# A change to a kernel

A Trainium2 kernel in raw Bass. Each change is traced through the code before it is run; then its result is given, and at the end why.

## The inputs

From the reference program:

~~~python
D_MODEL = 1024
BATCH = 1
SEQ = 1024
DEPTH = 1
N_MEM = 256
EPS = 1e-5
NEG_INF = -1e30
H_A = 8
HD_A = 64
D_A = H_A * HD_A
WIN_DIL = ((128, 1), (512, 4), (2048, 16))
BLK = 128
D_B = D_MODEL - D_A
S5_CH = 16
S5_G = D_B // S5_CH
S5_P = 64
D_IN = 3 * D_A + D_B
NUM_BUCKETS = 32
REL_MAX_DIST = 2048
H_X = 4
HD_X = 128
D_X = H_X * HD_X
N_EXPERTS = 32
TOP_K = 4
D_FF = D_MODEL
SWIGLU_ALPHA = 1.702
SWIGLU_LIMIT = 7.0
MOE_BLOCK = 128
kernel_name = "hybrid_dilated_s5_moe_trunk"
_drawn_inputs = setup_inputs
def setup_inputs(seed: int = 0) -> dict:
    key = jax.random.key(seed)
    ks = iter(jax.random.split(key, 40))
    def nrm(shape, scale):
        return scale * jax.random.normal(next(ks), shape, jnp.float32)
    def gain(shape):
        return 1.0 + nrm(shape, 0.01)
    L = DEPTH
    n_idx = jnp.arange(S5_P, dtype=jnp.float32)
    return {
        "x": nrm((BATCH, SEQ, D_MODEL), 1.0),
        "mem": nrm((BATCH, N_MEM, D_MODEL), 1.0),
        "rel_bias": nrm((NUM_BUCKETS, H_A), 0.2),
        "norm_mix": gain((L, D_MODEL)),
        "w_in": nrm((L, D_MODEL, D_IN), D_MODEL ** -0.5),
        "s5_a_re": -0.5 + nrm((L, S5_G, S5_P), 0.01),
        "s5_a_im": math.pi * n_idx + nrm((L, S5_G, S5_P), 0.01),
        "s5_b_re": nrm((L, S5_G, S5_P, S5_CH), (2 * S5_CH) ** -0.5),
        "s5_b_im": nrm((L, S5_G, S5_P, S5_CH), (2 * S5_CH) ** -0.5),
        "s5_c_re": nrm((L, S5_G, S5_CH, S5_P), (2 * S5_P) ** -0.5),
        "s5_c_im": nrm((L, S5_G, S5_CH, S5_P), (2 * S5_P) ** -0.5),
        "s5_log_dt": jax.random.uniform(next(ks), (L, S5_G), jnp.float32,
                                        math.log(1e-3), math.log(1e-1)),
        "s5_d": nrm((L, D_B), 1.0),
        "w_glu": nrm((L, D_B, D_B), D_B ** -0.5),
        "b_glu": nrm((L, D_B), 0.01),
        "g_out_attn": gain((L, D_A)),
        "g_out_ssm": gain((L, D_B)),
        "w_out": nrm((L, D_MODEL, D_MODEL), D_MODEL ** -0.5),
        "norm_xattn": gain((L, D_MODEL)),
        "norm_mem": gain((L, D_MODEL)),
        "w_xq": nrm((L, D_MODEL, D_X), D_MODEL ** -0.5),
        "w_xkv": nrm((L, D_MODEL, 2 * D_X), D_MODEL ** -0.5),
        "w_xo": nrm((L, D_X, D_MODEL), D_X ** -0.5),
        "norm_moe": gain((L, D_MODEL)),
        "w_router": nrm((L, D_MODEL, N_EXPERTS), D_MODEL ** -0.5),
        "b_router": nrm((L, N_EXPERTS), 0.01),
        "w1": nrm((L, N_EXPERTS, D_MODEL, 2 * D_FF), D_MODEL ** -0.5),
        "b1": nrm((L, N_EXPERTS, 2 * D_FF), 0.01),
        "w2": nrm((L, N_EXPERTS, D_FF, D_MODEL), D_FF ** -0.5),
        "b2": nrm((L, N_EXPERTS, D_MODEL), 0.01),
        "norm_final": gain((D_MODEL,)),
    }
def setup_inputs(seed=0):
    import zlib
    import numpy as np
    out = dict(_drawn_inputs(seed))
    spreads = {}
    factors = {'s5_a_re': 64.0,
     'b_glu': 5.786,
     'g_out_attn': 3.736,
     'g_out_ssm': 3.739,
     'norm_xattn': 8.0,
     'norm_mem': 8.0,
     'b1': 64.0,
     'b2': 64.0,
     'norm_final': 30.762,
     'norm_moe': 8.0,
     'b_router': 8.0}
    for name, (base, spread) in spreads.items():
        noise = np.random.default_rng([zlib.crc32(name.encode()), seed]).standard_normal(out[name].shape)
        drawn = base * np.exp(spread * noise) if base else spread * noise
        out[name] = __import__('jax').numpy.asarray(drawn.astype(out[name].dtype))
    for name, factor in factors.items():
        out[name] = (out[name] * factor).astype(out[name].dtype)
    return out
~~~

## The kernel

This version passes the check below. Parts that the changes do not touch are left out, as marked.

~~~python
import math
from collections import namedtuple
from contextlib import ExitStack
import numpy as np
import concourse.bass as bass
from concourse import mybir
F32 = mybir.dt.float32
I32 = mybir.dt.int32
U32 = mybir.dt.uint32
ACT = mybir.ActivationFunctionType
ALU = mybir.AluOpType
AX = mybir.AxisListType
P = 128
E = 32
D = 1024
S = 1024
NB = S // P
KC = D // P
# ... lines 19 to 26 left out
CH = 16
G = D_B // CH
ST = 64
T = 8
J = S // T
N_MEM, H_X, HD_X = 256, 4, 128
TOPK, F = 4, 1024
LIMIT, ALPHA = 7.0, 1.702
# ... lines 35 to 46 stand in the diff
ONEHOT_ROWS = NUM_BUCKETS + 1
def shape_constants():
    r = np.arange(64) - 31
    near = [P * delta - 4 * r - (e - 3) for e in range(7) for delta in (1, 0)]
# ... lines 51 to 65 left out
        self.eng, self.sem, self.n = eng, sem, 0
# ... lines 67 to 72 left out
def memory(nc, ctx):
    m = {}
    def at(name, kib, shape, dt=F32):
        t = nc.alloc_sbuf_tensor_at(name, shape, dt, offset=BASE + int(kib * KB))
        m[name] = t
        return t
# ... lines 79 to 203 left out
    at("gate_l", 51, [P, WIN])
    places = [8 * i if i < 6 else 64 + 8 * (i - 6) for i in range(RING)]
    m["we"] = [at(f"we{i}", kib, [P, KC, WIN]) for i, kib in enumerate(places)]
    at("xT", 130, [P, KC, WIN])
    at("actT", 138, [P, KC, WIN])
    at("act", 146, [P, 2, 512])
# ... lines 210 to 215 stand in the diff
    at("need_any", 55, [1, 1], I32)
    at("held_f", 55.125, [1, E])
    at("mask", 55.25, [P, 2])
    at("gx", 55.28125, [P, 3, 2], I32)
    at("sx", 55.3125, [P, 3, 2], I32)
    at("gs", 55.34375, [P, 3, 2])
# ... lines 222 to 234 left out
    m["ps"] = ctx.enter_context(nc.psum_tensor("ps", [P, 8, 512], F32))
    m["w_in"] = [nc.alloc_semaphore(name=f"we_in{i}") for i in range(RING)]
# ... lines 237 to 239 left out
def root(nc, m, ch, col, width, n=1):
    cols = slice(col, col + n)
# ... lines 242 to 244 left out
def phase_abc(nc, block, m, a, sem):
    x_in = [sem(f"x_in{b}") for b in range(NB)]
    mem_in, par_in, c_in, b_in, gain_in, mix_in, bn_in, oh_in = (
        sem(n) for n in ("mem_in", "par_in", "c_in", "b_in", "gain_in", "mix_in", "bn_in", "oh_in"))
    wa_in = [sem(f"wa_in{i}") for i in range(6)]
    line_out, skewed, u_out, U_in, zero_ok, pad_out, k_out, m1_in = (
        sem(n) for n in ("line_out", "skewed", "u_out", "U_in", "zero_ok", "pad_out", "k_out", "m1_in"))
# ... lines 252 to 256 left out
        sem(n) for n in ("lam_ok", "lam_act", "lam_inv", "s5_step", "prep_ok", "tables_ok", "bt_ok", "cp_step"))
    scan_step, ones_row = sem("scan_step"), sem("ones_row")
    scored, maxed, exped, den_step, divided, probs_t, near_ok, far_t, far_ok, valued, squares, normed = (
        sem(n) for n in ("scored", "maxed", "exped", "den_step", "divided", "probs_t", "near_ok", "far_t", "far_ok", "valued", "squares", "normed"))
# ... lines 261 to 265 left out
    banks, at = [], {}
    def plan(name, who):
        at[name] = len(banks)
        banks.append(who)
    for half in range(2):
# ... lines 271 to 305 left out
    def first(b):
# ... lines 307 to 313 left out
    def _(sp):
        def rows_in(b):
# ... lines 316 to 411 left out
        for half in range(2):
# ... lines 413 to 499 left out
    def _(dve):
# ... lines 501 to 531 left out
        wide = [P, G, CH]
# ... lines 533 to 624 left out
        def divide(t):
            lo = first(tiles[t][1])
            dve.wait_ge(exped, 2 * t + 2)
            cols = slice(2 * (t % 4), 2 * (t % 4) + 2)
# ... lines 629 to 850 left out
    def _(pool):
# ... lines 852 to 928 left out
        for dst, half, part, sign in ((F12[up, 0], up, 0, 1.0), (F12[dn, 0], dn, 1, -1.0), (F12[up, 1], up, 1, -1.0),
                                      (F12[dn, 1], dn, 0, -1.0)):
            ch.link(ts(dst, Pw[half, :, part, :], sign, None, ALU.mult))
        for dst, half, part, sign in ((G12[up, 0], up, 0, 1.0), (G12[dn, 0], dn, 1, 1.0), (G12[up, 1], up, 1, -1.0),
                                      (G12[dn, 1], dn, 0, 1.0)):
            ch.link(ts(dst, Pw[half, 0:T, part, :], sign, None, ALU.mult))
        for part in range(2):
            ch.link(nc.gpsimd.tensor_copy(m.a8[:, part, :], Pw[:, T, 0, :]))
        for dst, half, sign in ((m.a8[up, 2], up, 1.0), (m.a8[dn, 2], dn, -1.0), (m.a8[up, 3], up, -1.0), (m.a8[dn, 3], dn, 1.0)):
            ch.link(ts(dst, Pw[half, T, 1, :], sign, None, ALU.mult))
        pool.sem_inc(tables_ok, 1)
        wide = [P, G, CH]
# ... lines 941 to 976 left out
def phase_d(nc, block, m, a, sem):
# ... lines 978 to 981 left out
        sem(n) for n in ("gelued", "sq_b", "sq_h", "rooted_d", "step_pool", "step_dve", "step_act"))
    summed = sem("summed")
    gated, scaled_b, h_ready, xn_ready, maxed_x, exped_x, px_ready, y_added = (
        sem(n) for n in ("gated", "scaled_b", "h_ready", "xn_ready", "maxed_x", "exped_x", "px_ready", "y_added"))
    groups, at = [], {}
    def plan(name, count, by):
        at[name] = len(groups)
        groups.extend(by if isinstance(by, list) else [by] * count)
    both = ["act", "dve"]
# ... lines 991 to 1025 left out
        half, k = divmod(i, 8)
# ... lines 1027 to 1052 left out
    def _(pe):
        count = [0]
# ... lines 1055 to 1105 left out
        for half in range(2):
# ... lines 1107 to 1147 left out
    def _(dve):
# ... lines 1149 to 1196 left out
        def softmax_front(blk):
            cols = slice(4 * (blk % 2), 4 * (blk % 2) + 4)
# ... lines 1199 to 1204 left out
        def softmax_back(blk):
            cols = slice(4 * (blk % 2), 4 * (blk % 2) + 4)
# ... lines 1207 to 1305 left out
def phase_e(nc, block, m, a, sem):
# ... lines 1307 to 1320 left out
    def _(sp):
        sp.dma_start(a.acc_dram[0:S].rearrange("(b p) d -> p b d", p=P), m.h[:]).then_inc(acc_out, 16)
        sp.dma_start(a.acc_dram[S:S + WIN].rearrange("(b p) d -> p b d", p=P), m.h[:, 0:WIN // P]).then_inc(acc_out, 16)
        for half in range(2):
            if half:
                sp.wait_ge(xn3, 4)
            sp.dma_start(a.xn_dram[512 * half:512 * half + 512].rearrange("(b p) d -> p b d", p=P), (m.xn, m.xnb)[half][:]).then_inc(xn_out, 16)
        sp.wait_ge(acc_out, 32)
        sp.wait_ge(xn_out, 32)
        sp.wait_ge(xn3, 4)
# ... lines 1331 to 1337 stand in the diff
    def _(act):
        act.dma_start(m.wr[:], a.w_router.rearrange("(k p) n -> p k n", p=P)).then_inc(wr_in, 16)
        act.dma_start(m.br[:], a.b_router.rearrange("(n a) -> n a", a=1)).then_inc(wr_in, 16)
        for i in range(0, 16, 2):
            half, k = divmod(i, 8)
# ... lines 1343 to 1347 left out
    def _(pe):
        for half in range(2):
# ... lines 1350 to 1361 left out
        for half in range(2):
# ... lines 1363 to 1375 left out
        nc.tensor.matmul(bank(RK + 1)[:, 0:NB * E], m.ones[:], mask, start=True, stop=True).then_inc(filled, 1)
# ... lines 1377 to 1381 left out
    def _(dve):
# ... lines 1383 to 1391 left out
        for half in range(2):
            dve.wait_ge(filled, LG + half + 1)
            v.tensor_scalar(m.logitT[:, half * 512:(half + 1) * 512], bank(LG + half)[0:E, :], m.br[:], None, ALU.add).then_inc(e_dve, 1)
# ... lines 1395 to 1466 left out
    def _(pool):
# ... lines 1468 to 1471 left out
        g.iota(m.iota_w[:], [[1, WIN]], base=0, channel_multiplier=0, allow_small_or_imprecise_dtypes=True).then_inc(consts, 1)
        g.iota(m.tok1[:], [[P, NB]], base=1, channel_multiplier=1, allow_small_or_imprecise_dtypes=True)
        g.iota(m.rev[:], [[-1, E]], base=E - 1, channel_multiplier=0, allow_small_or_imprecise_dtypes=True).then_inc(consts, 1)
        g.iota(m.at_row[:], [[P, NB]], base=0, channel_multiplier=1, allow_small_or_imprecise_dtypes=True).then_inc(consts, 1)
# ... lines 1476 to 1479 left out
        g.iota(m.dumpid[:], [[0, WIN // 2], [P, 2]], base=DUMP + 1, channel_multiplier=1, allow_small_or_imprecise_dtypes=True).then_inc(consts, 1)
# ... lines 1481 to 1483 left out
def piece_source(a, s, i, e):
    if SLOT_WIDTH[s] > P:
        if i < 8:
            lo = F * (i % 2) + WIN * (i // 2)
            src = a.w1[bass.ds(e, 1), :, lo:lo + WIN]
        else:
            lo = WIN * (i - 8)
            src = a.w2[bass.ds(e, 1), :, lo:lo + WIN]
        return src.rearrange("o (k p) n -> p (o k) n", p=P)
    if i < 8:
        c, part, half = i // 4, i // 2 % 2, i % 2
        src = a.w1[bass.ds(e, 1), 512 * half:512 * half + 512, F * part + 512 * c:F * part + 512 * c + 512]
    else:
        half, n = divmod(i - 8, 2)
# ... lines 1498 to 1521 stand in the diff
        sem(n) for n in ("l2_full", "l2_dve", "o_ready", "idx_ok", "col_ok", "init_f", "need_ok"))
    more = {n: sem("more_" + n) for n in ("idx", "in", "xt", "xc", "w", "row", "l1", "glu", "sig", "act", "at", "ac", "l2", "o", "out", "free", "seen")}
    groups, at = [], {}
    def plan(name, who):
        at[name] = len(groups)
        groups.append(who)
    def plan_x(s):
        for half in range(tiles_of[s]):
# ... lines 1530 to 1545 stand in the diff
        if groups[g] == "out":
            s, i = next(name[1:] for name in at if at[name] == g)
# ... lines 1548 to 1570 stand in the diff
            eng.wait_ge(l2_full, l2_before[s] + (2 * (i - 8) + 2 if wide[s] else i - 7))
    def out_ready(s, half):
# ... lines 1573 to 1603 stand in the diff
                    sp.reg_load(left, m.need[0:1, bass.ds(s * NB + w, 1)])
                    with sp.If(sp.snap(left, min_val=0, max_val=1) > 0):
                        e = sp.snap(reg, min_val=0, max_val=E - 1)
                        n = sp.snap(count, min_val=0, max_val=E * NB)
                        sp.wait_ge(more["free"], n + 1)
                        load_rows(sp, m, a, NARROW, e, more["row"])
                        for i in range(PIECES):
                            sp.dma_start(piece_view(m, NARROW, i), piece_source(a, NARROW, i, e)).then_inc(more["w"], 16)
                        sp.reg_add(count, count, 1)
                    sp.reg_mov(left, 0)
            sp.reg_mov(count, 0)
        sp.reg_mov(flag, 0)
    @block.gpsimd
# ... lines 1617 to 1627 stand in the diff
                    q = out_tile(s - 3, half)
                    pool.wait_ge(scattered[q % 2], 16 * (q // 2 + 1))
# ... lines 1630 to 1635 stand in the diff
            if wide[s]:
                g.tensor_copy(m.b1s[:, c, :], m.b1T[:, bass.ds(e * 16, 16)]).then_inc(col_ok, 1)
                g.tensor_copy(m.b2s[:, c, :], m.b2T[:, bass.ds(e * KC, KC)]).then_inc(col_ok, 1)
        def gather(s):
            for half in range(tiles_of[s]):
                q, rows = tile0[s] + half, P if half == 0 else rest[s]
# ... lines 1642 to 1647 stand in the diff
            for half in range(tiles_of[s]):
                q, rows = out_tile(s, half), P if half == 0 else rest[s]
                pool.wait_ge(o_ready, out_ready(s, half))
                if half == 0 and s:
                    before = out_tile(s - 1, tiles_of[s - 1] - 1)
# ... lines 1653 to 1673 stand in the diff
        pool.reg_load(flag, m.need_any[0:1, 0:1])
        with pool.If(pool.snap(flag, min_val=0, max_val=1) > 0):
            count, left = pool.alloc_register("count_pool"), pool.alloc_register("left_pool")
            pool.reg_mov(count, 0)
            with pool.Fori(0, E) as s:
                with pool.Fori(0, NB) as w:
                    pool.reg_load(left, m.need[0:1, bass.ds(s * NB + w, 1)])
                    with pool.If(pool.snap(left, min_val=0, max_val=1) > 0):
                        n = pool.snap(count, min_val=0, max_val=E * NB)
                        pool.wait_ge(more["idx"], n * 2 + 2)
                        pool.sem_inc(more["seen"], 1)
                        pool.indirect_dma_start(m.xg0[:], None, a.xn_dram, bass.IndirectOffsetOnAxis(m.gx[:, 0, 0:1], 0),
                                                bounds_check=last_token, oob_is_err=False).then_inc(more["in"], 16)
                        pool.wait_ge(more["o"], n * 2 + 2)
                        pool.sem_inc(more["seen"], 1)
                        pool.indirect_dma_start(a.acc_dram, bass.IndirectOffsetOnAxis(m.sx[:, 0, 0:1], 0), m.orow0[:], None,
                                                bounds_check=last_row, oob_is_err=True, compute_op=ALU.add).then_inc(more["out"], 16)
# ... lines 1691 to 1697 left out
    def _(pe):
# ... lines 1699 to 1703 left out
            emit(t_bank(n)).then_inc(t_full, 1)
            group[0] += 1
        def x_in(s):
# ... lines 1707 to 1712 stand in the diff
                            k = 4 * quarter + i
                            last = nc.tensor.transpose(out[:, P * i:P * i + P], xg[q % 2][:, k * P:(k + 1) * P], m.ident[:])
                        return last
                    put(emit)
        def rows_out(s, half):
            if half == 0:
                pe.wait_ge(l2_dve, l2_dve_before[s + 1])
# ... lines 1720 to 1724 left out
                put(emit)
        def x_ready(s):
            for half in range(tiles_of[s]):
# ... lines 1728 to 1755 stand in the diff
                    if c == 1 and part == 0:
# ... lines 1757 to 1779 stand in the diff
            elif s:
                pe.wait_ge(o_ready, o_before[s])
        def act_in(s, c):
            pe.wait_ge(acted, acts_before[s] + c + 1)
# ... lines 1784 to 1788 left out
        def broad(s):
            W = SLOT_WIDTH[s]
            x_ready(s)
            for j in range(JF):
                bank = m.ps[:, j % 4, :]
                if j >= 4:
                    pe.wait_ge(l1_free, free_before[s] + j - 3)
                elif j == 0 and s:
                    pe.wait_ge(l1_free, free_before[s])
                for part in range(2):
                    i = 2 * (j // 2) + part
                    if j % 2 == 0:
                        piece_ready(s, i)
                    view = piece_view(m, s, i)
                    for k in range(KC):
                        last = nc.tensor.matmul(bank[:, part * WIN:part * WIN + W], view[:, k, (j % 2) * P:(j % 2 + 1) * P], m.xT[:, k, 0:W],
                                                start=(k == 0), stop=(k == KC - 1))
# ... lines 1806 to 1812 stand in the diff
                if j % 2 == 0 and ks[0] == 0:
                    piece_ready(s, i)
                view = piece_view(m, s, i)
                for k in ks:
                    last = nc.tensor.matmul(m.ps[:, 4 + j % 2, 0:W], view[:, k, (j % 2) * P:(j % 2 + 1) * P], m.actT[:, k, 0:W],
                                            start=(k == 0), stop=(k == KC - 1))
                if ks[-1] == KC - 1:
                    last.then_inc(l2_full, 1)
            second_free(s)
            pe.wait_ge(acted, acts_before[s] + 3)
            second(0, range(6))
            second(1, range(6))
            pe.wait_ge(acted, acts_before[s] + 4)
            second(0, range(6, KC))
            second(1, range(6, KC))
# ... lines 1828 to 1836 stand in the diff
        pe.reg_load(flag, m.need_any[0:1, 0:1])
        with pe.If(pe.snap(flag, min_val=0, max_val=1) > 0):
            count, left = pe.alloc_register("count_pe"), pe.alloc_register("left_pe")
            pe.reg_mov(count, 0)
            with pe.Fori(0, E) as s:
                with pe.Fori(0, NB) as w:
                    pe.reg_load(left, m.need[0:1, bass.ds(s * NB + w, 1)])
                    with pe.If(pe.snap(left, min_val=0, max_val=1) > 0):
# ... lines 1845 to 1851 left out
                        pe.wait_ge(more["row"], n * 96 + 96)
                        pe.wait_ge(more["w"], n * 16 * PIECES + 16 * PIECES)
# ... lines 1854 to 1857 left out
                        for i in range(8):
                            c, part, half = i // 4, i // 2 % 2, i % 2
# ... lines 1860 to 1877 left out
                        pe.reg_add(count, count, 1)
                    pe.reg_mov(left, 0)
            pe.reg_mov(count, 0)
        pe.reg_mov(flag, 0)
    @block.vector
# ... lines 1883 to 1888 stand in the diff
        v.memset(m.crow[:], 0.0).then_inc(init_f, 1)
        def x_out(s):
            W = SLOT_WIDTH[s]
            for half in range(tiles_of[s]):
                g = at[("X", s, half, 0)]
                dve.wait_ge(t_full, g + 1)
                cols = P if half == 0 else rest[s]
# ... lines 1896 to 1903 left out
        def narrow(s):
            for c in range(2):
                sg, glu, lin = m.sg[:, c, :], m.glu[:, c, :], m.lin[:, c, :]
                if acts_before[s] + c > 1:
                    dve.wait_ge(acted, acts_before[s] + c - 1)
                dve.wait_ge(l1_full, l1_before[s] + 4 * c + 2)
                v.tensor_scalar(glu, m.ps[:, c, :], LIMIT, None, ALU.min).then_inc(glu_ok, 1)
                dve.wait_ge(l1_full, l1_before[s] + 4 * c + 4)
                v.tensor_scalar(lin, m.ps[:, 2 + c, :], LIMIT + 1, 1.0 - LIMIT, ALU.min, ALU.max).then_inc(l1_free, 1)
                dve.wait_ge(swished, acts_before[s] + c + 1)
# ... lines 1914 to 1918 left out
        def broad(s):
            C, col = SLOT_WIDTH[s], s % 3
            dve.wait_ge(col_ok, 2 * wide[:s + 1].count(True))
            def front(j):
                bank, b, i = m.ps[:, j % 4, :], (j // 2) % 2, j % 2
                if i == 0 and acts_before[s] + j // 2 > 1:
                    dve.wait_ge(acted, acts_before[s] + j // 2 - 1)
                dve.wait_ge(l1_full, l1_before[s] + j + 1)
                v.tensor_scalar(m.glu[:, b, i * WIN:i * WIN + C], bank[:, 0:C], m.b1s[:, col, j:j + 1], LIMIT, ALU.add, ALU.min).then_inc(glu_ok, 1)
                v.tensor_scalar(m.lin[:, b, i * WIN:i * WIN + C], bank[:, WIN:WIN + C], m.b1s[:, col, JF + j:JF + j + 1], LIMIT + 1, ALU.add, ALU.min).then_inc(l1_free, 1)
            def pair(t, b):
                return t[:, b, :].rearrange("p (i w) -> p i w", i=2)[:, :, 0:C]
            def back(p):
                b = p % 2
                sg, glu, lin = pair(m.sg, b), pair(m.glu, b), pair(m.lin, b)
                dve.wait_ge(swished, acts_before[s] + p + 1)
                link(v.tensor_tensor(sg, sg, glu, ALU.mult))
                v.scalar_tensor_tensor(out=m.actT[:, 2 * p:2 * p + 2, 0:C], in0=lin, scalar=1.0 - LIMIT, in1=sg, op0=ALU.max, op1=ALU.mult).then_inc(acted, 1)
# ... lines 1937 to 1943 left out
        def second(s, C, col):
            if s and wide[s - 1]:
                dve.wait_ge(t_full, at[("O", s - 1, 3)] + 1)
            for j in range(KC):
                dve.wait_ge(l2_full, l2_before[s] + j + 1)
                v.tensor_scalar(m.outT[:, j, 0:C], m.ps[:, 4 + j % 2, 0:C], m.b2s[:, col, j:j + 1], None, ALU.add).then_inc(l2_dve, 1)
        v.tensor_scalar(lin_bias, lin_bias, 1.0, None, ALU.add).then_inc(init_f, 1)
# ... lines 1951 to 1955 left out
        link(v.tensor_tensor(m.over[:], m.held_f[:].unsqueeze(2).to_broadcast([1, E, NB]), m.lim[:], ALU.is_gt))
        link(v.scalar_tensor_tensor(out=m.lim[:], in0=start, scalar=float(P), in1=width, op0=ALU.add, op1=ALU.is_gt))
        link(v.tensor_tensor(m.over[:], m.over[:], m.lim[:], ALU.mult))
# ... lines 1959 to 1973 stand in the diff
        dve.reg_load(flag, m.need_any[0:1, 0:1])
# ... lines 1975 to 1981 stand in the diff
                dve.reg_load(reg, m.slot_e[0:1, bass.ds(s, 1)])
                with dve.Fori(0, NB) as w:
                    dve.reg_load(left, m.need[0:1, bass.ds(s * NB + w, 1)])
                    with dve.If(dve.snap(left, min_val=0, max_val=1) > 0):
                        n = dve.snap(count, min_val=0, max_val=E * NB)
                        col = dve.snap(reg, min_val=0, max_val=E - 1) * NB + w
                        dve.wait_ge(more["free"], n + 1)
                        held, mv = m.mask[:, 0:1], m.mask[:, 1:2]
                        v.tensor_copy(m.gs[:, 0, 0:1], m.gate_l[:, bass.ds(col, 1)]).then_inc(more["glu"], 1)
                        v.tensor_tensor(held, m.at_row[:, bass.ds(w, 1)], m.widths[:, bass.ds(s, 1)], ALU.is_lt).then_inc(more["glu"], 1)
                        v.tensor_tensor(mv, m.dumpid[:, 0:1], m.idx_s[:, bass.ds(col, 1)], ALU.subtract).then_inc(more["glu"], 1)
# ... lines 1993 to 1996 left out
                        v.tensor_tensor(m.gx[:, 0, 0:1], held, m.idx_g[:, bass.ds(col, 1)], ALU.add).then_inc(more["idx"], 1)
                        v.tensor_tensor(m.sx[:, 0, 0:1], mv, m.idx_s[:, bass.ds(col, 1)], ALU.add).then_inc(more["idx"], 1)
# ... lines 1999 to 2003 left out
                        for c in range(2):
                            v.tensor_scalar(m.glu[:, c, :], m.ps[:, c, :], LIMIT, None, ALU.min).then_inc(more["glu"], 1)
# ... lines 2006 to 2019 left out
    def _(act):
        def x_out(s):
            for half in range(tiles_of[s]):
                g = at[("X", s, half, 1)]
                act.wait_ge(t_full, g + 1)
                cols = P if half == 0 else rest[s]
# ... lines 2026 to 2029 left out
        def rows_out(s, half):
            q, rows = out_tile(s, half), P if half == 0 else rest[s]
            if q >= 2:
                act.wait_ge(scattered[q % 2], 16 * (q // 2))
            act.wait_ge(idx_ok, 3 * s + 3)
            for quarter in range(2):
                g = at[("O", s, 2 * half + quarter)]
                act.wait_ge(t_full, g + 1)
                nc.scalar.activation(orow[q % 2][0:rows, quarter * 512:(quarter + 1) * 512], t_bank(g)[0:rows, :], ACT.Identity,
                                     scale=m.gs[0:rows, s % 3, half:half + 1]).then_inc(o_ready, 1)
        def swish(s, p, C):
            if acts_before[s] + p > 1:
                act.wait_ge(acted, acts_before[s] + p - 1)
            src, dst = m.glu[:, p % 2, :], m.sg[:, p % 2, :]
            if wide[s]:
                act.wait_ge(glu_ok, glu_before[s] + 2 * p + 2)
                src, dst = (t.rearrange("p (i w) -> p i w", i=2)[:, :, 0:C] for t in (src, dst))
            else:
# ... lines 2048 to 2066 stand in the diff
                    swish(s, c, P)
                    if c == 0 and s and wide[s - 1]:
                        rows_out(s - 1, 0)
                        rows_out(s - 1, 1)
# ... lines 2071 to 2077 stand in the diff
                    act.wait_ge(scattered[q % 2], 16 * (q // 2))
                act.wait_ge(idx_ok, 3 * s + 3)
                for n in range(2):
                    act.wait_ge(l2_full, l2_before[s] + n + 3)
                    nc.scalar.activation(orow[q % 2][:, n * 512:(n + 1) * 512], m.ps[:, 4 + n, :], ACT.Identity,
                                         scale=m.gs[:, s % 3, 0:1]).then_inc(o_ready, 1)
# ... lines 2084 to 2086 left out
        with act.If(act.snap(flag, min_val=0, max_val=1) > 0):
            count, left = act.alloc_register("count_act"), act.alloc_register("left_act")
            act.reg_mov(count, 0)
            with act.Fori(0, E) as s:
                with act.Fori(0, NB) as w:
                    act.reg_load(left, m.need[0:1, bass.ds(s * NB + w, 1)])
                    with act.If(act.snap(left, min_val=0, max_val=1) > 0):
# ... lines 2094 to 2097 left out
                        for r in range(2):
                            nc.scalar.activation(m.orow0[:, r * 512:(r + 1) * 512], m.ps[:, 4 + r, :], ACT.Identity,
                                                 scale=m.gs[:, 0, 0:1]).then_inc(more["o"], 1)
# ... lines 2101 to 2104 left out
def phase_g(nc, block, m, a, sem):
# ... lines 2106 to 2108 left out
    def _(sp):
        for b in range(NB):
            sp.dma_start(m.fin[:, b], a.acc_dram[b * P:(b + 1) * P]).then_inc(f_in[b], 16)
# ... lines 2112 to 2139 left out
def hybrid_trunk_kernel(nc, aps):
    aps = dict(aps, **{name: nc.dram_tensor(name, shape, F32).ap() for name, shape in _SCRATCH.items()})
    a = namedtuple("Arrays", aps)(**aps)
    with ExitStack() as ctx:
        ctx.enter_context(nc.allow_non_contiguous_dma(reason="gains and parameters stand by column, a few KB in all"))
        m = memory(nc, ctx)
        for phase in PHASES:
            held = []
            def sem(name):
                held.append(nc.alloc_semaphore(name=name))
                return held[-1]
# ... lines 2151 to 2179 left out
~~~

## The check

Each version is built for the chip and then run in the instruction-level simulator with its race detector on. The run must end, and the outputs must be finite and agree with the reference within bounds. A version can fail by a data race, a semaphore race, a deadlock, NaN or inf, wrong values, a read of memory that it has not written, or a refusal by the build. The simulator fills memory that was never written with NaN and refuses most reads of bytes that still belong to an earlier tile. The race detector takes semaphore waits and drains, with what follows from them, as order. Queue order serves between TensorE's matmuls and transposes, except in the row-tile case below; on another engine it does not order a compute instruction's write after an earlier compute instruction's read, whatever the distance. It also counts as data races, when nothing orders them, two engines on one PSUM bank and 32-partition quadrant, reads included; two matmuls from different row tiles of one tiling mode into one bank and quadrant; and two Pool instructions in which different Q7 cores both read or both write the same 16 partitions, the cores being counted from each operand's start partition. A wait on an engine's compute instruction covers its earlier compute instructions. Most reads of SBUF or PSUM bytes last written under another tensor's name are refused, padding included.

## Change 1, to the kernel above

~~~diff
--- before.py
+++ after.py
@@ -35,12 +35,14 @@
 LINE, FAR_LINE, BIAS = 1280, 896, 448
 WIN = 256
 NWIN = S // WIN
-RANK_WIDTH = (256, 224, 200, 168, 164, 164, 160, 160, 160, 156, 144, 136, 136, 132) + (P,) * 18
-RANK = tuple(r for i in range(14) for r in (i, 31 - i)) + (17, 16, 15, 14)
-SLOT_WIDTH = tuple(RANK_WIDTH[r] for r in RANK)
+RANK_WIDTH = (256, 224, 200, 168, 164, 164, 160, 160, 160, 156, 144, 136, 136, 132) + (P,) * 16 + (64, 64)
+SLOTS = ((0,), (30, 31)) + tuple((r,) for i in range(1, 14) for r in (i, 30 - i)) + ((16,), (15,), (14,))
+SLOT_WIDTH = tuple(RANK_WIDTH[r[0]] if len(r) == 1 else P for r in SLOTS)
+NS = len(SLOTS)
 PIECES, RING = 12, 14
 PRELOADED = PIECES
-NARROW = E - 1
+PIECE0 = tuple(PIECES * sum(len(r) for r in SLOTS[:s]) for s in range(NS + 1))
+NARROW = NS - 1
 DUMP = S
 KB = 1024
 BASE = 16640
@@ -210,6 +212,9 @@
     at("outT", 150, [P, KC, WIN])
     at("orow0", 158, [P, D])
     at("orow1", 162, [P, D])
+    at("high", 168, [P, WIN])
+    at("sel", 169, [P, P])
+    at("low", 169.5, [P, 2])
     at("lim", 52, [1, E, NB])
     at("over", 53, [1, E, NB])
     at("need", 54, [1, E * NB], I32)
@@ -1331,7 +1336,7 @@
         sp.wait_ge(filled, 18)
         sp.wait_ge(sorted_ok, 1)
         first = sp.alloc_register("expert_first")
-        sp.reg_load(first, m.slot_e[0:1, RANK[0]:RANK[0] + 1])
+        sp.reg_load(first, m.slot_e[0:1, SLOTS[0][0]:SLOTS[0][0] + 1])
         for i in range(PRELOADED):
             load_piece(sp, m, a, 0, i, sp.snap(first, min_val=0, max_val=E - 1))
     @block.scalar
@@ -1498,24 +1503,26 @@
         src = a.w2[bass.ds(e, 1), 512 * half:512 * half + 512, 512 * n:512 * n + 512]
     return src.rearrange("o (k p) n -> p (o k) n", p=P)
 def piece_view(m, s, i):
-    tile = m.we[(PIECES * s + i) % RING]
+    tile = m.we[(PIECE0[s] + i) % RING]
     return tile[:] if SLOT_WIDTH[s] > P else tile[:].rearrange("p k n -> p (k n)").rearrange("p (k n) -> p k n", n=512)
 def load_piece(sp, m, a, s, i, e):
-    n = PIECES * s + i
-    return sp.dma_start(piece_view(m, s, i), piece_source(a, s, i, e)).then_inc(m.w_in[n % RING], 16)
-def load_rows(sp, m, a, s, e, sem):
+    n = PIECE0[s] + i
+    return sp.dma_start(piece_view(m, s, i), piece_source(a, s, i // len(SLOTS[s]), e)).then_inc(m.w_in[n % RING], 16)
+def load_rows(sp, m, a, s, e, sem, row=0):
     for r in range(4):
-        sp.dma_start(m.brow[32 * r:32 * r + 1, s % 2, :], a.b1[bass.ds(e, 1), 512 * r:512 * r + 512]).then_inc(sem, 16)
+        sp.dma_start(m.brow[32 * r + row:32 * r + row + 1, s % 2, :], a.b1[bass.ds(e, 1), 512 * r:512 * r + 512]).then_inc(sem, 16)
     for r in range(2):
-        sp.dma_start(m.crow[32 * r:32 * r + 1, s % 2, :], a.b2[bass.ds(e, 1), 512 * r:512 * r + 512]).then_inc(sem, 16)
+        sp.dma_start(m.crow[32 * r + row:32 * r + row + 1, s % 2, :], a.b2[bass.ds(e, 1), 512 * r:512 * r + 512]).then_inc(sem, 16)
 def phase_f(nc, block, m, a, sem):
     wide = [w > P for w in SLOT_WIDTH]
+    paired = [len(r) == 2 for r in SLOTS]
     rest = [w - P for w in SLOT_WIDTH]
     tiles_of = [2 if x else 1 for x in wide]
-    tile0 = [sum(tiles_of[:s]) for s in range(E + 1)]
+    tile0 = [sum(tiles_of[:s]) for s in range(NS + 1)]
     JF = F // P
     row_in = [sem("row_in0"), sem("row_in1")]
     gathered, scattered = [sem("gathered0"), sem("gathered1")], [sem("scattered0"), sem("scattered1")]
+    high_in, low_ok, pair_in, pair_out = sem("high_in"), sem("low_ok"), sem("pair_in"), sem("pair_out")
     rows_done, t_full, t_act, t_dve = (sem(n) for n in ("rows_done", "t_full", "t_act", "t_dve"))
     l1_full, l1_free, glu_ok, swished, acted, step_f = (sem(n) for n in ("l1_full", "l1_free", "glu_ok", "swished", "acted", "step_f"))
     l2_full, l2_dve, o_ready, idx_ok, col_ok, init_f, need_ok = (
@@ -1530,16 +1537,16 @@
             plan(("X", s, half, 0), "dve")
             plan(("X", s, half, 1), "act")
     plan_x(0)
-    for s in range(E):
+    for s in range(NS):
         if s and wide[s - 1]:
             for i in range(4):
                 plan(("O", s - 1, i), "out")
         if not wide[s]:
             plan(("A", s, 0), "act")
             plan(("A", s, 1), "act")
-        if s + 1 < E:
+        if s + 1 < NS:
             plan_x(s + 1)
-    taken = [at[("X", s, half, 1)] + 1 for s in range(E) for half in range(tiles_of[s])]
+    taken = [at[("X", s, half, 1)] + 1 for s in range(NS) for half in range(tiles_of[s])]
     def t_bank(g):
         return m.ps[:, 6 + g % 2, :]
     def t_copied(eng, g):
@@ -1548,23 +1555,25 @@
             eng.wait_ge(o_ready, o_before[s] + i + 1)
         else:
             eng.wait_ge(t_act if groups[g] == "act" else t_dve, groups[:g + 1].count(groups[g]))
-    l1_of = [JF] * E
+    l1_of = [JF] * NS
     free_of = [JF if x else 2 for x in wide]
-    free_before = [sum(free_of[:s]) for s in range(E + 1)]
-    l1_before = [sum(l1_of[:s]) for s in range(E + 1)]
+    free_before = [sum(free_of[:s]) for s in range(NS + 1)]
+    l1_before = [sum(l1_of[:s]) for s in range(NS + 1)]
     acts_of = [4 if x else 2 for x in wide]
-    acts_before = [sum(acts_of[:s]) for s in range(E + 1)]
+    acts_before = [sum(acts_of[:s]) for s in range(NS + 1)]
     l2_of = [KC if x else 4 for x in wide]
-    l2_before = [sum(l2_of[:s]) for s in range(E + 1)]
-    l2_dve_before = [sum(KC if x else 0 for x in wide[:s]) for s in range(E + 1)]
-    narrow_before = [wide[:s].count(False) for s in range(E + 1)]
+    l2_before = [sum(l2_of[:s]) for s in range(NS + 1)]
+    l2_dve_before = [sum(KC if x else 0 for x in wide[:s]) for s in range(NS + 1)]
+    narrow_before = [wide[:s].count(False) for s in range(NS + 1)]
     rows_of = [4 if x else 2 for x in wide]
-    o_before = [sum(rows_of[:s]) for s in range(E + 1)]
+    o_before = [sum(rows_of[:s]) for s in range(NS + 1)]
     xg, orow = (m.xg0, m.xg1), (m.orow0, m.orow1)
     def out_tile(s, half):
         return tile0[s] + half
+    rows_in = [6 * sum(len(SLOTS[t]) for t in range(s + 1) if not wide[t] and t % 2 == s % 2) for s in range(NS)]
     def piece_used(eng, n):
-        s, i = divmod(n, PIECES)
+        s = max(t for t in range(NS) if PIECE0[t] <= n)
+        i = (n - PIECE0[s]) // len(SLOTS[s])
         if i < 8:
             eng.wait_ge(l1_full, l1_before[s] + (2 * (i // 2) + 2 if wide[s] else i + 1))
         else:
@@ -1573,31 +1582,41 @@
         return o_before[s] + 2 * (half + 1)
     @block.sync
     def _(sp):
-        regs = [sp.alloc_register("expert_sp0"), sp.alloc_register("expert_sp1")]
-        sp.wait_ge(init_f, 5)
-        for s in range(E):
-            reg = regs[s % 2]
-            sp.reg_load(reg, m.slot_e[0:1, RANK[s]:RANK[s] + 1])
-            e = sp.snap(reg, min_val=0, max_val=E - 1)
+        regs = [sp.alloc_register(f"expert_sp{i}") for i in range(4)]
+        sp.wait_ge(init_f, 8)
+        for s in range(NS):
+            experts = []
+            for i, rank in enumerate(SLOTS[s]):
+                reg = regs[2 * (s % 2) + i]
+                sp.reg_load(reg, m.slot_e[0:1, rank:rank + 1])
+                experts.append(sp.snap(reg, min_val=0, max_val=E - 1))
             if not wide[s]:
                 held = [t for t in range(s) if not wide[t] and t % 2 == s % 2]
                 if held:
                     sp.wait_ge(rows_done, 2 * narrow_before[held[-1] + 1])
-                load_rows(sp, m, a, s, e, row_in[s % 2])
-            for i in range(PIECES):
-                n = PIECES * s + i
+                for i, e in enumerate(experts):
+                    load_rows(sp, m, a, s, e, row_in[s % 2], 2 * i)
+            if s == 0:
+                sp.dma_start(m.high[ST:P], m.gate_l[0:ST]).then_inc(high_in, 16)
+                for r in range(4):
+                    sp.dma_start(m.sel[32 * r:32 * r + 1, 0:ST], m.ones[0:1, 0:ST]).then_inc(high_in, 16)
+                    sp.dma_start(m.sel[32 * r + 2:32 * r + 3, ST:P], m.ones[0:1, ST:P]).then_inc(high_in, 16)
+                for r in (2, 3):
+                    sp.dma_start(m.sel[32 * r + 1:32 * r + 2, :], m.ones[0:1, :]).then_inc(high_in, 16)
+            for i in range(PIECES * len(experts)):
+                n = PIECE0[s] + i
                 if n < PRELOADED:
                     continue
                 if n >= RING:
                     piece_used(sp, n - RING)
-                load_piece(sp, m, a, s, i, e)
+                load_piece(sp, m, a, s, i, experts[i % len(experts)])
         flag = sp.alloc_register("more_sp")
         sp.wait_ge(need_ok, 4)
         sp.reg_load(flag, m.need_any[0:1, 0:1])
         with sp.If(sp.snap(flag, min_val=0, max_val=1) > 0):
             count, reg, left = sp.alloc_register("count_sp"), sp.alloc_register("expert_sp"), sp.alloc_register("left_sp")
             sp.reg_mov(count, 0)
-            piece_used(sp, PIECES * E - 1)
+            piece_used(sp, PIECE0[NS] - 1)
             with sp.Fori(0, E) as s:
                 sp.reg_load(reg, m.slot_e[0:1, bass.ds(s, 1)])
                 with sp.Fori(0, NB) as w:
@@ -1617,11 +1636,14 @@
     def _(pool):
         g = nc.gpsimd
         last_row, last_token = pool.to_reg(S + WIN - 1), pool.to_reg(S - 1)
-        regs = [pool.alloc_register("expert_pool0"), pool.alloc_register("expert_pool1")]
+        regs = [pool.alloc_register(f"expert_pool{i}") for i in range(4)]
         def columns(s):
-            reg = regs[s % 2]
-            pool.reg_load(reg, m.slot_e[0:1, RANK[s]:RANK[s] + 1])
-            e = pool.snap(reg, min_val=0, max_val=E - 1)
+            experts = []
+            for i, rank in enumerate(SLOTS[s]):
+                reg = regs[2 * (s % 2) + i]
+                pool.reg_load(reg, m.slot_e[0:1, rank:rank + 1])
+                experts.append(pool.snap(reg, min_val=0, max_val=E - 1))
+            e = experts[0]
             if s >= 3:
                 pool.wait_ge(o_ready, o_before[s - 2])
                 for half in range(tiles_of[s - 3]):
@@ -1630,6 +1652,15 @@
                 if wide[s - 3]:
                     pool.wait_ge(l2_dve, l2_dve_before[s - 2])
             c = s % 3
+            if paired[s]:
+                pool.wait_ge(high_in, 16 * 11)
+                for i, x in enumerate(experts):
+                    g.tensor_copy(m.gx[:, c, i:i + 1], m.idx_g[:, bass.ds(x * NB, 1)]).then_inc(idx_ok if i else low_ok, 1)
+                    g.tensor_copy(m.sx[:, c, i:i + 1], m.idx_s[:, bass.ds(x * NB, 1)]).then_inc(idx_ok if i else low_ok, 1)
+                g.tensor_tensor(m.low[:, 1:2], m.gate_l[:, bass.ds(e * NB, 1)], m.low[:, 0:1], ALU.mult).then_inc(low_ok, 1)
+                pool.wait_ge(low_ok, 3 * paired[:s + 1].count(True))
+                g.tensor_tensor(m.gs[:, c, 0:1], m.low[:, 1:2], m.high[:, bass.ds(experts[1] * NB, 1)], ALU.add).then_inc(idx_ok, 1)
+                return
             g.tensor_copy(m.gx[:, c, :], m.idx_g[:, bass.ds(e * NB, 2)]).then_inc(idx_ok, 1)
             g.tensor_copy(m.sx[:, c, :], m.idx_s[:, bass.ds(e * NB, 2)]).then_inc(idx_ok, 1)
             g.tensor_copy(m.gs[:, c, :], m.gate_l[:, bass.ds(e * NB, 2)]).then_inc(idx_ok, 1)
@@ -1642,6 +1673,11 @@
                 if q >= 2:
                     pool.wait_ge(t_full, taken[q - 2])
                 pool.wait_ge(idx_ok, 3 * s + 1)
+                if paired[s]:
+                    for i in range(2):
+                        pool.indirect_dma_start(xg[q % 2][ST * i:ST * i + ST, :], None, a.xn_dram, bass.IndirectOffsetOnAxis(m.gx[0:ST, s % 3, i:i + 1], 0),
+                                                bounds_check=last_token, oob_is_err=False).then_inc(gathered[q % 2] if i else pair_in, 16)
+                    continue
                 pool.indirect_dma_start(xg[q % 2][0:rows, :], None, a.xn_dram, bass.IndirectOffsetOnAxis(m.gx[0:rows, s % 3, half:half + 1], 0),
                                         bounds_check=last_token, oob_is_err=False).then_inc(gathered[q % 2], 16)
         def scatter(s):
@@ -1653,21 +1689,28 @@
                     for p in (before, before - 1)[:tiles_of[s - 1]]:
                         pool.wait_ge(scattered[p % 2], 16 * (p // 2 + 1))
                 pool.wait_ge(idx_ok, 3 * s + 2)
+                if paired[s]:
+                    pool.indirect_dma_start(a.acc_dram, bass.IndirectOffsetOnAxis(m.sx[0:ST, s % 3, 0:1], 0), orow[q % 2][0:ST, :], None,
+                                            bounds_check=last_row, oob_is_err=True, compute_op=ALU.add).then_inc(pair_out, 16)
+                    pool.wait_ge(pair_out, 16 * paired[:s + 1].count(True))
+                    pool.indirect_dma_start(a.acc_dram, bass.IndirectOffsetOnAxis(m.sx[0:ST, s % 3, 1:2], 0), orow[q % 2][ST:P, :], None,
+                                            bounds_check=last_row, oob_is_err=True, compute_op=ALU.add).then_inc(scattered[q % 2], 16)
+                    continue
                 pool.indirect_dma_start(a.acc_dram, bass.IndirectOffsetOnAxis(m.sx[0:rows, s % 3, half:half + 1], 0), orow[q % 2][0:rows, :], None,
                                         bounds_check=last_row, oob_is_err=True, compute_op=ALU.add).then_inc(scattered[q % 2], 16)
-        pool.wait_ge(init_f, 5)
+        pool.wait_ge(init_f, 8)
         columns(0)
         gather(0)
         columns(1)
-        for s in range(E):
-            if s + 1 < E:
+        for s in range(NS):
+            if s + 1 < NS:
                 gather(s + 1)
             if s:
                 scatter(s - 1)
-            if s + 2 < E:
+            if s + 2 < NS:
                 columns(s + 2)
-        scatter(E - 1)
-        for q in (tile0[E] - 1, tile0[E] - 2):
+        scatter(NS - 1)
+        for q in (tile0[NS] - 1, tile0[NS] - 2):
             pool.wait_ge(scattered[q % 2], 16 * (q // 2 + 1))
         flag = pool.alloc_register("more_pool")
         pool.wait_ge(need_ok, 4)
@@ -1707,6 +1750,8 @@
             for half in range(tiles_of[s]):
                 q = tile0[s] + half
                 pe.wait_ge(gathered[q % 2], 16 * (q // 2 + 1))
+                if paired[s]:
+                    pe.wait_ge(pair_in, 16 * paired[:s + 1].count(True))
                 for quarter in range(2):
                     def emit(out):
                         for i in range(4):
@@ -1728,28 +1773,37 @@
                 for quarter in range(2):
                     t_copied(pe, at[("X", s, half, quarter)])
         def piece_ready(s, i):
-            n = PIECES * s + i
+            n = PIECE0[s] + i
             pe.wait_ge(m.w_in[n % RING], 16 * (n // RING + 1))
+        def rows_by_weights(s, i, bank, moved, half):
+            shared = len(SLOTS[s])
+            views = []
+            for x in range(shared):
+                piece_ready(s, shared * i + x)
+                views.append(piece_view(m, s, shared * i + x))
+            for k in range(4):
+                for x, view in enumerate(views):
+                    cols = slice(ST * x, ST * x + ST) if shared == 2 else slice(0, P)
+                    last = nc.tensor.matmul(m.ps[cols, bank, :], moved[:, 4 * half + k, cols], view[:, k, :], start=False,
+                                            stop=(half == 1 and k == 3), skip_group_check=True)
+            return last
         def narrow(s):
             x_ready(s)
             if s:
                 pe.wait_ge(l1_free, free_before[s])
-            loads = sum(1 for t in range(s) if not wide[t] and t % 2 == s % 2)
-            pe.wait_ge(row_in[s % 2], 16 * 6 * (loads + 1))
+            pe.wait_ge(row_in[s % 2], 16 * rows_in[s])
+            if paired[s]:
+                pe.wait_ge(high_in, 16 * 11)
             for r in range(4):
-                k = 2 if r >= 2 else 1
-                last = nc.tensor.matmul(m.ps[:, r, :], m.ones[32 * r:32 * r + k, :], m.brow[32 * r:32 * r + k, s % 2, :],
+                k = 3 if paired[s] else 2 if r >= 2 else 1
+                last = nc.tensor.matmul(m.ps[:, r, :], (m.sel if paired[s] else m.ones)[32 * r:32 * r + k, :], m.brow[32 * r:32 * r + k, s % 2, :],
                                         start=True, stop=False, skip_group_check=True)
             last.then_inc(rows_done, 1)
             for c in range(2):
                 for part in range(2):
                     for half in range(2):
                         i = 4 * c + 2 * part + half
-                        piece_ready(s, i)
-                        view = piece_view(m, s, i)
-                        for k in range(4):
-                            last = nc.tensor.matmul(m.ps[:, 2 * part + c, :], m.xT[:, 4 * half + k, 0:P], view[:, k, :], start=False,
-                                                    stop=(half == 1 and k == 3), skip_group_check=True)
+                        last = rows_by_weights(s, i, 2 * part + c, m.xT, half)
                         last.then_inc(l1_full, 1)
                     if c == 0 and s and wide[s - 1]:
                         rows_out(s - 1, part)
@@ -1757,23 +1811,19 @@
                         act_in(s, 0)
             second_free(s)
             for n in range(2):
-                last = nc.tensor.matmul(m.ps[:, 4 + n, :], m.ones[32 * n:32 * n + 1, :], m.crow[32 * n:32 * n + 1, s % 2, :],
+                k = 3 if paired[s] else 1
+                last = nc.tensor.matmul(m.ps[:, 4 + n, :], (m.sel if paired[s] else m.ones)[32 * n:32 * n + k, :], m.crow[32 * n:32 * n + k, s % 2, :],
                                         start=True, stop=False, skip_group_check=True)
             last.then_inc(rows_done, 1)
             for half in range(2):
                 if half:
                     act_in(s, 1)
-                    if s + 1 < E:
+                    if s + 1 < NS:
                         x_in(s + 1)
                 t_copied(pe, at[("A", s, half)])
                 for n in range(2):
                     i = 8 + 2 * half + n
-                    piece_ready(s, i)
-                    view = piece_view(m, s, i)
-                    for k in range(4):
-                        last = nc.tensor.matmul(m.ps[:, 4 + n, :], m.actT[:, 4 * half + k, 0:P], view[:, k, :], start=False,
-                                                stop=(half == 1 and k == 3), skip_group_check=True)
-                    last.then_inc(l2_full, 1)
+                    rows_by_weights(s, i, 4 + n, m.actT, half).then_inc(l2_full, 1)
         def second_free(s):
             if s and wide[s - 1]:
                 pe.wait_ge(l2_dve, l2_dve_before[s])
@@ -1806,7 +1856,7 @@
                 last.then_inc(l1_full, 1)
                 if j in (1, 3) and s and wide[s - 1]:
                     rows_out(s - 1, j // 2)
-            if s + 1 < E:
+            if s + 1 < NS:
                 x_in(s + 1)
             def second(j, ks):
                 i = 8 + j // 2
@@ -1828,9 +1878,9 @@
             for j in range(2, KC):
                 pe.wait_ge(l2_dve, l2_dve_before[s] + j - 1)
                 second(j, range(KC))
-        pe.wait_ge(init_f, 5)
+        pe.wait_ge(init_f, 8)
         x_in(0)
-        for s in range(E):
+        for s in range(NS):
             (broad if wide[s] else narrow)(s)
         flag = pe.alloc_register("more_pe")
         pe.wait_ge(need_ok, 4)
@@ -1883,6 +1933,9 @@
     def _(dve):
         v = nc.vector
         v.memset(m.outT[:], 0.0).then_inc(init_f, 1)
+        v.memset(m.sel[:], 0.0).then_inc(init_f, 1)
+        v.memset(m.high[:], 0.0).then_inc(init_f, 1)
+        v.tensor_scalar(m.low[:, 0:1], m.at_row[:, 0:1], float(ST), None, ALU.is_lt).then_inc(init_f, 1)
         v.memset(m.xg1[:], 0.0).then_inc(init_f, 1)
         lin_bias = m.b1T[:].rearrange("p (e h j) -> p e h j", h=2, j=JF)[:, :, 1, :]
         v.memset(m.brow[:], 1.0).then_inc(init_f, 1)
@@ -1959,15 +2012,15 @@
         v.tensor_copy(m.need[:], m.over[:].rearrange("p e w -> p (e w)")).then_inc(need_ok, 1)
         v.reduce_max(m.need_any[:], m.over[:].rearrange("p e w -> p (e w)"), AX.X).then_inc(need_ok, 1)
         x_out(0)
-        for s in range(E):
+        for s in range(NS):
             if wide[s]:
                 C, col = broad(s)
-                if s + 1 < E:
+                if s + 1 < NS:
                     x_out(s + 1)
                 second(s, C, col)
             else:
                 narrow(s)
-                if s + 1 < E:
+                if s + 1 < NS:
                     x_out(s + 1)
         flag = dve.alloc_register("more_dve")
         dve.wait_ge(need_ok, 4)
@@ -1975,7 +2028,7 @@
         with dve.If(dve.snap(flag, min_val=0, max_val=1) > 0):
             count, left, reg = dve.alloc_register("count_dve"), dve.alloc_register("left_dve"), dve.alloc_register("expert_dve")
             dve.reg_mov(count, 0)
-            for q in (tile0[E] - 1, tile0[E] - 2):
+            for q in (tile0[NS] - 1, tile0[NS] - 2):
                 dve.wait_ge(scattered[q % 2], 16 * (q // 2 + 1))
             dve.sem_inc(more["free"], 1)
             with dve.Fori(0, E) as s:
@@ -2048,19 +2101,19 @@
                 act.wait_ge(glu_ok, glu_before[s] + p + 1)
             nc.scalar.activation(dst, src, ACT.Sigmoid, scale=ALPHA).then_inc(swished, 1)
         glu_of = [JF if x else 2 for x in wide]
-        glu_before = [sum(glu_of[:s]) for s in range(E + 1)]
+        glu_before = [sum(glu_of[:s]) for s in range(NS + 1)]
         def act_out(s, c):
             g = at[("A", s, c)]
             act.wait_ge(t_full, g + 1)
             nc.scalar.activation(m.actT[:, 4 * c:4 * c + 4, 0:P], t_bank(g).rearrange("p (k t) -> p k t", t=P), ACT.Copy).then_inc(t_act, 1)
         x_out(0)
-        for s in range(E):
+        for s in range(NS):
             if wide[s]:
                 for p in range(4):
                     swish(s, p, SLOT_WIDTH[s])
                     if p < 2 and s and wide[s - 1]:
                         rows_out(s - 1, p)
-                if s + 1 < E:
+                if s + 1 < NS:
                     x_out(s + 1)
             else:
                 for c in range(2):
@@ -2071,7 +2124,7 @@
                     if c == 1:
                         act_out(s, 0)
                 act_out(s, 1)
-                if s + 1 < E:
+                if s + 1 < NS:
                     x_out(s + 1)
                 q = out_tile(s, 0)
                 if q >= 2:
~~~

### Trace

**Step 1. Hunks in order.**
- Constants: `RANK_WIDTH` ends in (64, 64). `SLOTS` puts ranks 30 and 31 in slot 1. `NS`, `PIECE0` and a new `NARROW` appear.
- Memory: `high` at 168 KiB (1 KiB), `sel` at 169 (512 B), `low` at 169.5 (8 B).
- Phase e preload takes its register from `SLOTS[0][0]`.
- `piece_view`, `load_piece` and `load_rows` take the new numbering, the expert from parity, and a row offset.
- Phase f gets semaphores `high_in`, `low_ok`, `pair_in`, `pair_out`, and tables sized by `NS`.
- sp: two registers per slot, 11 small DMAs at s=0, 24 pieces for slot 1.
- Pool: paired `columns`, `gather` and `scatter`.
- PE: `rows_by_weights`, `sel` as bias weights, new waits.
- DVE: three more initial writes. `init_f` waits go from 5 to 8.
- ACT and DVE loops run to `NS`.

**Step 2. Slot list.** `SLOTS` is (0), (30,31), then for i=1..13 (i),(30-i), then (16),(15),(14). That makes 1+1+26+3 = 31 slots holding 32 distinct ranks. Wide slots are 0,2,...,26. Narrow slots are 1,3,...,27 and 28,29,30. `PIECE0` is 0, 12, 36, 48, ..., and `PIECE0[31]` is 384. `RANK_WIDTH` has 14+16+2 = 32 entries. Rank 0 is still slot 0, so the preload of pieces 0..11 matches. The numbering is consistent.

**Step 3. Does the weight ring hang or mix experts?** Piece 12+j of slot 1 is loaded with source j//2 and `experts[j % 2]`. PE asks for `shared * i + x`, so i=0 uses pieces 12 and 13 and i=11 uses 34 and 35. Loading n=14 waits on use of piece 0. Loading n=26 waits on piece 12: s=1, i=0, `l1_full` at `l1_before[1]` + 1 = 9, raised after both experts' matmuls. n=35 waits for piece 21, i=4, count 13, and no PE step before that needs piece 35. n=36 waits for piece 22, i=5. The end, n=383, gives s=30, i=11, and `l2_full` at `l2_before[30]` + 4, that slot's last count. Each load waits on an earlier use, so no cycle forms.

**Step 4. Initial writes.** `init_f` is raised by `outT`, `sel`, `high`, `low`, `xg1`, `brow`, `crow` and `lin_bias`: eight. The sp, pool and pe waits are all 8. The sp DMAs into `sel` and `high` follow that wait, so the memsets are ordered first. `low[:, 0:1]` is `at_row` < 64; the iota for `at_row` has multiplier 1 and base 0, giving ones on partitions 0..63.

**Step 5. `high_in`.** One DMA for `high`, 4×2 for `sel` and 2 more make 11. Both waiters ask `16 * 11`, the full total, so no partial completion satisfies them; the Trainium skill's DMA page says only the full increment proves landing. sp issues them at s=0, blocked by nothing but `init_f`, so `columns(1)` before pool's main loop cannot deadlock.

**Step 6. Bias matmul.** With k=3, bank r takes `sel[32r:32r+3]` against `brow[32r:32r+3]`. Row 0 is ones on columns 0..63 with expert 30's bias. Row 2 is ones on 64..127 with expert 31's. Row 1 is ones only for r=2,3, against the 1.0 left by the `brow` memset: the linear half's +1. For r=0,1 that row is zero times 1.0. For `crow`, n=0,1, row 1 is zero on both sides. All rows are written. `start=True` covers 128 partitions of the bank, so every column bit is set.

**Step 7. Do the half-width matmuls lose sums or collide?** x=0 writes `m.ps[0:64, bank]` from 64 stationary columns, x=1 writes partitions 64..127; both contract over K=128 with `start=False`. By the Trainium skill's PSUM page a flagless matmul adds where the bit is set, and neither clears the other. The quadrants are disjoint (0,1 and 2,3) and the row tile is the same full one. A start at 64 is a legal column tile. `last` is the x=1, k=3 matmul, and the engine page says matmuls complete in order, so one increment covers both halves.

**Step 8. Bias row loads.** Slot 1 issues 12 loads on `row_in[1]`; `rows_in[1]` is 6×2 = 12. Slot 3 expects 18 and loads only after `rows_done` reaches 2, both bias reads of slot 1. Slot 28 expects 6 and slot 30 expects 12 on `row_in[0]`. Later unpaired slots read k=1 or 2, so the stale row 2 is ignored.

**Step 9. Pool columns.** i=0 raises `low_ok` twice. i=1 raises `idx_ok` to 3s+1 and 3s+2. The product raises `low_ok` to 3, which is waited before `gs` is formed. The gather's wait 3s+1 = 4 is met by expert 31's `gx` copy, and expert 30's copy is earlier on Pool, so the wait covers it. The scatter's 3s+2 covers both `sx` copies likewise. `gs` is gate×low plus `high`, whose upper half holds `gate_l` rows 0..63 shifted by 64 and whose lower half is zero, so both experts get their own gates. All operands are SBUF and start at partition 0.

**Step 10. Gather.** Slot 1 has q=2, `xg0`, after `t_full` reaches `taken[0]`. Rows 0..63 raise `pair_in`, rows 64..127 raise `gathered[0]`. PE waits 32 on `gathered[0]` and 16 on `pair_in` before transposing. Each of the two DMAs has its own wait.

**Step 11. Scatter, the likeliest race.** Both experts use window 0, so tokens and dump rows can repeat between the two accumulates. `pool.wait_ge(pair_out, 16 * ...)` stands between them, and slot 0's two scatters are waited before the first. Slot 2 waits on `scattered[0]` for q=2, raised by the second. Reuse of `orow0` and of column 1 by `columns(4)` waits on the same count, which follows the first as well.

**Step 12. Tokens beyond 64.** The repair loop masks rows with `at_row` < `m.widths`. The lines filling `m.widths` and the first `m.lim` are left out, so whether they follow `RANK_WIDTH` is not visible. `NARROW` moves from 31 to 30, so the loop's `brow` half moves from 1 to 0; `load_rows` follows it, and PE's reading lines are left out. Neither gives a visible fault.

**Step 13. Space.** `orow1` ends at 166 KiB and the printed ring and work tiles stay below 168. Neighbours near 168..169.508 are left out, so no total can be formed. Each new tile is written under its own name before its first read.

**Step 14. Weighing.** No printed line produces a failure. The riskiest new access is the second accumulate into `acc_dram`, closed by the `pair_out` wait. What remains open is hidden: `m.widths`, the repair loop's `brow` index and the tiles around 168 KiB. The forecast is a pass.

Verdict before the run: it passes the check (chance of passing: 77 in 100).

### Result

The version passed the check. It also gave the right result on a Trainium2 chip.

## Why change 1 passed

A near version failed with a data race:

~~~text
RaceCondition: Serialization hazard (Pool instruction with Q7 core 4 reading SBUF partitions 64-79 then Pool instruction with Q7 core 0 reading SBUF partitions 64-79): the earlier instruction completes at semaphore $116 >= 16 and engine Pool has only waited for $116 >= 0 when the current instruction issues; two Q7 cores both reading, or both writing, the same 16 SBUF partitions at the same time can corrupt data and hang the Pool engine (seen on trn2 hardware). Make the Pool engine wait for the earlier instruction's completion before it issues the current one.
Earlier instruction:
[cut]
~~~

From that version to this one (the hunks that bear on the fault; 2 others are left out):

~~~diff
--- before.py
+++ after.py
@@ -215,4 +215,5 @@
     at("high", 168, [P, WIN])
     at("sel", 169, [P, P])
+    at("low", 169.5, [P, 2])
     at("lim", 52, [1, E, NB])
     at("over", 53, [1, E, NB])
@@ -1583,6 +1584,5 @@
     def _(sp):
         regs = [sp.alloc_register(f"expert_sp{i}") for i in range(4)]
-        sp.dma_start(m.high[ST:P], m.gate_l[0:ST]).then_inc(high_in, 16)
-        sp.wait_ge(init_f, 6)
+        sp.wait_ge(init_f, 8)
         for s in range(NS):
             experts = []
@@ -1598,4 +1598,5 @@
                     load_rows(sp, m, a, s, e, row_in[s % 2], 2 * i)
             if s == 0:
+                sp.dma_start(m.high[ST:P], m.gate_l[0:ST]).then_inc(high_in, 16)
                 for r in range(4):
                     sp.dma_start(m.sel[32 * r:32 * r + 1, 0:ST], m.ones[0:1, 0:ST]).then_inc(high_in, 16)
@@ -1652,8 +1653,4 @@
                     pool.wait_ge(l2_dve, l2_dve_before[s - 2])
             c = s % 3
-            if paired[s] or (s and paired[s - 1]):
-                pool.wait_ge(idx_ok, 3 * s)
-                if any(wide[:s]):
-                    pool.wait_ge(col_ok, 2 * wide[:s].count(True))
             if paired[s]:
                 pool.wait_ge(high_in, 16 * 11)
@@ -1661,7 +1658,7 @@
                     g.tensor_copy(m.gx[:, c, i:i + 1], m.idx_g[:, bass.ds(x * NB, 1)]).then_inc(idx_ok if i else low_ok, 1)
                     g.tensor_copy(m.sx[:, c, i:i + 1], m.idx_s[:, bass.ds(x * NB, 1)]).then_inc(idx_ok if i else low_ok, 1)
-                g.tensor_copy(m.gs[0:ST, c, 0:1], m.gate_l[0:ST, bass.ds(e * NB, 1)]).then_inc(low_ok, 1)
+                g.tensor_tensor(m.low[:, 1:2], m.gate_l[:, bass.ds(e * NB, 1)], m.low[:, 0:1], ALU.mult).then_inc(low_ok, 1)
                 pool.wait_ge(low_ok, 3 * paired[:s + 1].count(True))
-                g.tensor_copy(m.gs[ST:P, c, 0:1], m.high[ST:P, bass.ds(experts[1] * NB, 1)]).then_inc(idx_ok, 1)
+                g.tensor_tensor(m.gs[:, c, 0:1], m.low[:, 1:2], m.high[:, bass.ds(experts[1] * NB, 1)], ALU.add).then_inc(idx_ok, 1)
                 return
             g.tensor_copy(m.gx[:, c, :], m.idx_g[:, bass.ds(e * NB, 2)]).then_inc(idx_ok, 1)
@@ -1938,4 +1935,6 @@
         v.memset(m.outT[:], 0.0).then_inc(init_f, 1)
         v.memset(m.sel[:], 0.0).then_inc(init_f, 1)
+        v.memset(m.high[:], 0.0).then_inc(init_f, 1)
+        v.tensor_scalar(m.low[:, 0:1], m.at_row[:, 0:1], float(ST), None, ALU.is_lt).then_inc(init_f, 1)
         v.memset(m.xg1[:], 0.0).then_inc(init_f, 1)
         lin_bias = m.b1T[:].rearrange("p (e h j) -> p e h j", h=2, j=JF)[:, :, 1, :]
~~~

The easiest place to break was the gate column of the paired slot, whose upper 64 rows need values held in partitions 0..63. The near version built it with `g.tensor_copy(m.gs[ST:P, c, 0:1], m.high[ST:P, ...])`, a Pool operand starting at partition 64. Cores are counted from the operand's start (message and check text), so core 0 reads partitions 64-79, as the message says of the later instruction. An earlier Pool instruction starting at 0 reads them with core 4.

The printed part of the message does not name that pair. The increment of 16 makes a slot 0 gather likely: `gather(0)` precedes `columns(1)` and reads `m.gx[0:rows, ...]` with rows 128 for half 0. The near version's waits on `idx_ok` and `col_ok` cover no gather, matching "only waited for $116 >= 0".

This version forms `m.low[:, 1:2]` as gate times `m.low[:, 0:1]`, then adds `m.high[:, ...]`. Every Pool compute operand in the paired branch starts at partition 0, so each core keeps its own 16 partitions and the extra waits could go. The full-height add now reads the lower half of `high`, which `v.memset(m.high[:], 0.0)` zeroes; sp's DMA into the upper half follows `init_f` 8. The mask in `low` removes gate rows 64..127.

The trace in hindsight. Step 9 decided it: "All operands are SBUF and start at partition 0", with `low_ok` at 3 before the add. It recorded that fact without naming the Q7 core hazard it removes, and step 14 ranked the second accumulate as riskiest instead, so the main risk was closed only in passing. The recounts hold: 31 slots, 384 pieces, 11 DMAs or 176 on `high_in`, eight `init_f` increments, 12 then 18 row loads. Steps 12 and 13 rested on left-out lines. The pass settles for this input that space and tile overlap near 168 KiB are sound; whether the repair loop ran is not shown, so its `m.widths` and `brow` index stay open.

To carry over. When a change makes a Pool compute instruction work on part of the partitions, count the Q7 cores from each operand's start and compare with the unwaited Pool instructions before it, gathers included; a mask and an add from partition 0 keep the cores aligned.
